# A change to a kernel

A Trainium2 kernel in Tile. Each change is traced through the code before it is run; then its result is given, and at the end why.

## The inputs

From the reference program:

~~~python
D_MODEL = 1024
BATCH = 1
SEQ = 1024
DEPTH = 1
GLA_HEADS = 4
GLA_DK = D_MODEL // 2 // GLA_HEADS
GLA_DV = D_MODEL // GLA_HEADS
GLA_RANK = 16
GLA_GATE_NORM = 16.0
GDN_HEADS = 8
GDN_DK = D_MODEL // GDN_HEADS
GDN_DV = D_MODEL // GDN_HEADS
CONV_K = 4
CHUNK = 64
D_FF = 4 * D_MODEL
EPS = 1e-6
GLA_QK = GLA_HEADS * GLA_DK
GLA_V = GLA_HEADS * GLA_DV
GDN_QK = GDN_HEADS * GDN_DK
GDN_V = GDN_HEADS * GDN_DV
GDN_CONV_DIM = 2 * GDN_QK + GDN_V
IN_WIDTHS = (GLA_QK, GLA_QK, GLA_V, GLA_V, GLA_RANK,
             GDN_CONV_DIM, GDN_V, GDN_HEADS, GDN_HEADS,
             D_MODEL, D_MODEL)
IN_DIM = 2 * GLA_QK + 2 * GLA_V + GLA_RANK + GDN_CONV_DIM + GDN_V + 2 * GDN_HEADS + 2 * D_MODEL
kernel_name = 'hybrid_gla_gdn_gated_merge_block'
_drawn_inputs = setup_inputs
def setup_inputs(seed: int = 0) -> dict:
    key = jax.random.key(seed)
    ks = jax.random.split(key, 24)
    L, D = DEPTH, D_MODEL
    f32 = jnp.float32
    def nrm(k, shape, scale):
        return jax.random.normal(k, shape, f32) * scale
    def gain(k, n):
        return 1.0 + 0.02 * jax.random.normal(k, (L, n), f32)
    dt = jnp.exp(jax.random.uniform(ks[13], (L, GDN_HEADS), f32, np.log(1e-3), np.log(1e-1)))
    return {
        'x': jax.random.normal(ks[0], (BATCH, SEQ, D), f32),
        'c': jax.random.normal(ks[1], (BATCH, D), f32),
        'ada_w': nrm(ks[2], (L, D, 6 * D), D ** -0.5),
        'ada_b': nrm(ks[3], (L, 6 * D), 0.02),
        'pre_mix_w': gain(ks[4], D),
        'post_mix_w': gain(ks[5], D),
        'pre_mlp_w': gain(ks[6], D),
        'post_mlp_w': gain(ks[7], D),
        'w_in': nrm(ks[8], (L, D, IN_DIM), D ** -0.5),
        'gla_w_lr': nrm(ks[9], (L, GLA_RANK, GLA_QK), GLA_RANK ** -0.5),
        'gla_b_lr': nrm(ks[10], (L, GLA_QK), 0.1),
        'gla_onorm_w': gain(ks[11], GLA_DV),
        'gdn_conv_w': nrm(ks[12], (L, CONV_K, GDN_CONV_DIM), CONV_K ** -0.5),
        'gdn_a_log': jnp.log(jax.random.uniform(ks[14], (L, GDN_HEADS), f32, 1.0, 16.0)),
        'gdn_dt_bias': dt + jnp.log(-jnp.expm1(-dt)),
        'gdn_onorm_w': gain(ks[15], GDN_DV),
        'w_branch_gla': nrm(ks[16], (L, GLA_V, D), GLA_V ** -0.5),
        'w_branch_gdn': nrm(ks[17], (L, GDN_V, D), GDN_V ** -0.5),
        'w_out': nrm(ks[18], (L, D, D), D ** -0.5),
        'mlp_w1': nrm(ks[19], (L, D, D_FF), D ** -0.5),
        'mlp_w2': nrm(ks[20], (L, D_FF, D), D_FF ** -0.5),
    }
def setup_inputs(seed=0):
    import zlib
    import numpy as np
    out = dict(_drawn_inputs(seed))
    spreads = {}
    factors = {'pre_mix_w': 3.241,
     'post_mix_w': 4.996,
     'pre_mlp_w': 19.06,
     'post_mlp_w': 24.034,
     'gla_onorm_w': 31.208,
     'gdn_onorm_w': 32.409,
     'gla_b_lr': 3.012}
    for name, (base, spread) in spreads.items():
        noise = np.random.default_rng([zlib.crc32(name.encode()), seed]).standard_normal(out[name].shape)
        drawn = base * np.exp(spread * noise) if base else spread * noise
        out[name] = __import__('jax').numpy.asarray(drawn.astype(out[name].dtype))
    for name, factor in factors.items():
        out[name] = (out[name] * factor).astype(out[name].dtype)
    return out
~~~

## The kernel

This version passes the check below. Parts that the changes do not touch are left out, as marked.

~~~python
from contextlib import ExitStack, nullcontext
import concourse.bass as bass
import concourse.tile as tile
from concourse import mybir
from concourse.masks import make_identity
from concourse._compat import with_exitstack
F32 = mybir.dt.float32
F32R = mybir.dt.float32r
I32 = mybir.dt.int32
U32 = mybir.dt.uint32
AF = mybir.ActivationFunctionType
ALU = mybir.AluOpType
# ... lines 13 to 16 left out
NT = 8
# ... lines 18 to 37 left out
def block_kernel(ctx: ExitStack, tc: tile.TileContext, x, c, ada_w, ada_b, pre_mix_w, post_mix_w,
# ... lines 39 to 50 left out
    dr = ctx.enter_context(tc.tile_pool(name="dr", bufs=1, space=DRAM))
    V, A, G, T = engines = [InOrder(tc, e) for e in (nc.vector, nc.scalar, nc.gpsimd, nc.tensor)]
    DMA, ST = InOrder(tc, nc.sync), nc.scalar
# ... lines 54 to 58 left out
    def t4(shape=(128, 1024), dt=F32, p="t", tag="w4"):
        return w4.tile(list(shape), dt, tag=tag, name=nm(p), bufs=tag_bufs[tag])
# ... lines 61 to 64 left out
    def dump(name, src, dst=None):
        if dbg and name in dbg:
            DMA.dma_start(dbg[name] if dst is None else dst(dbg[name]), src)
# ... lines 68 to 91 left out
        A.activation(t, ps, AF.Tanh, scale=0.5)
# ... lines 93 to 96 left out
        A.activation(dst, src, AF.Tanh, scale=0.5)
# ... lines 98 to 101 left out
    strict = (*engines, DMA)
# ... lines 103 to 114 left out
    for i in range(NT):
        xt = t4(p="x")
        DMA.dma_start(xt, x[i * 128:(i + 1) * 128, :])
# ... lines 118 to 147 left out
    bm1 = cp.tile([128, 8], F32, name="bm1")
    def load_w(w, c0, n=256):
        raw = rp.tile([128, 8, n], F32, tag="raw", name=nm("raw"))
        last["dma"] = DMA.dma_start(raw, w[:, c0:c0 + n].rearrange("(k p) c -> p k c", p=128)).ins
        return raw
    araw, raws0 = {}, {}
    def ada_load(p):
        for kp in range(4):
            r_ = araw[(p, kp)] = t4((128, 2, 2, 256), p="araw", tag=("hd" if p == 0 else ("sl", "wt")[kp // 2] if p == 1 else "w4"))
            for s_ in range(2):
                DMA.dma_start(r_[:, :, s_, :], ada_w[kp * 256:(kp + 1) * 256, s_ * 1024 + p * 256:s_ * 1024 + (p + 1) * 256]
                              .rearrange("(k p) c -> p k c", p=128))
    ada_load(0)
    raw_k = load_w(w_in, C_DK)
    for (o, c0) in ((0, C_LR), (16, C_BETA)):
        DMA.dma_start(raw_lba[:, :, o:o + 16], w_in[:, c0:c0 + 16].rearrange("(k p) c -> p k c", p=128))
    for p in range(1, 4):
        ada_load(p)
    raws0[C_DK + 256] = load_w(w_in, C_DK + 256)
    ssq = cp.tile([128, 8], F32, name="ssq")
    sc = cp.tile([128, 8], F32, name="sc")
    sct = cp.tile([128, 8], F32, name="sct")
    sc32 = one[:, 128:384].rearrange("p (k m) -> p k m", k=8)
    xT = [t4(p="xT") for _ in range(8)]
    def x_sq(i):
        A.activation(xT[i], xs[i], AF.Square, accum_out=ssq[:, i:i + 1])
    def x_root(i0, n):
        v = small(n, "xv")
        V.tensor_scalar(v, ssq[:, i0:i0 + n], 1.0 / D, EPS, ALU.mult, ALU.add)
        return rsqrt(v, n)
    def x_scale(i0, n, r):
        for i in range(n):
            V.tensor_scalar(xs[i0 + i], xs[i0 + i], r[:, i:i + 1], None, ALU.mult)
    def x_tr(i, ds):
        for d in ds:
            T.transpose(banks[d][:, i % 4 * 128:(i % 4 + 1) * 128], xs[i][:, d * 128:(d + 1) * 128], ident)
    def x_copy(E, g, d):
        h_ = slice(g * 512, (g + 1) * 512)
        (A.copy if E is A else V.tensor_copy)(xT[d][:, h_], banks[d])
    accs, pac, pcol = {}, {}, {}
    def ada_pe(p):
        pac[p] = pat()
        for k in range(8):
            j = k % 4 * 32
            T.matmul(pac[p][j:j + 32, :], sc32[:, k, :], araw[(p, k // 2)][:, k % 2].rearrange("p a b -> p (a b)"),
                     start=(k < 4), stop=(k >= 4))
    def ada_out(p):
        accs[p] = t4((128, 512), p="acc")
        A.copy(accs[p], pac[p])
    def ada_fin(p):
        pcol[p] = pat()
        for i in range(4):
            T.matmul(pcol[p][:, i:i + 1], accs[p][:, i * 128:(i + 1) * 128], ones[:, 0:1], start=True, stop=True)
    def ada_cols(p):
        d = slice(2 * p, 2 * p + 2)
        V.tensor_tensor(am1[:, d], pcol[p][:, 2:4], premix[:, d], ALU.mult)
        V.tensor_tensor(am1[:, d], am1[:, d], bm1[:, d], ALU.add)
        V.tensor_tensor(sh1[:, d], pcol[p][:, 0:2], adab[:, d], ALU.add)
    hH, hL, hs = [None] * 8, [None] * 8, [None] * 8
    h_d = [dr.tile([2, 128, 1024], F32, name=f"h_d{i}") for i in range(4)]
    def high(p):
        for d in (2 * p, 2 * p + 1):
            hH[d] = t4(dt=F32R, p="hH")
            for c_ in (slice(0, 512), slice(512, 1024)) if d == 0 else (slice(0, 1024),):
                A.activation(hH[d][:, c_], xT[d][:, c_], AF.Identity, scale=am1[:, d:d + 1], bias=sh1[:, d:d + 1])
    def low(p):
        for d in (2 * p, 2 * p + 1):
# ... lines 215 to 221 stand in the diff
            t = L[k] if lo else H[k]
            return t[:, hf * 512:(hf + 1) * 512]
        return get
    h_rhs = rhs_full(hH, hL)
    def warm(ap, n):
        for _ in range(n):
            T.transpose(ap, ident, ident)
    cols, ps, ps2 = pat(), pmt(), pmt()
    banks = [ps[:, 0:512], ps[:, 512:1024], ps2[:, 0:512], ps2[:, 512:1024], pat(), pat(), pat(), None]
    for i in (0, 1):
        x_sq(i)
    x_scale(0, 2, x_root(0, 2))
    for i in (0, 1):
        x_tr(i, range(7))
    warm(cols[:, 384:512], 12)
    T.transpose(cols[:, :95], vt, ident[:95, :95])
    T.transpose(cols[:, 128:224], cvt, ident[:96, :96])
    warm(cols[:, 384:512], 4)
    for i in (2, 3):
        x_sq(i)
    x_scale(2, 2, x_root(2, 2))
    V.tensor_copy(vcol, cols[:, :95])
    V.tensor_scalar(ccol, cols[:, 128:224], 0.5, None, ALU.mult)
    V.tensor_scalar(vcol[:, 92:95], vcol[:, 92:95], 0.5, None, ALU.mult)
    ccl, adab, premix, premlp = vcol[:, 0:8], vcol[:, 8:56], vcol[:, 56:64], vcol[:, 64:72]
    blr, gon, don = vcol[:, 88:92], vcol[:, 92:94], vcol[:, 94:95]
    V.scalar_tensor_tensor(bm1, adab[:, 8:16], 1.0, premix, ALU.add, ALU.mult)
    for i in (2, 3):
        x_tr(i, range(7))
    banks[7] = pat()
    warm(banks[7][:, 384:512], 16)
    for i in range(4):
        x_tr(i, (7,))
    for i in range(4, 8):
        x_sq(i)
    r4 = x_root(4, 4)
    sigmoid(sct, ccl, V)
    V.tensor_mul(sc, ccl, sct)
    V.tensor_copy(sc32[:, :, 0], sc)
    x_scale(4, 4, r4)
    for d in range(8):
        x_copy(A, 0, d)
    ps, ps2 = pmt(), pmt()
    banks = [ps[:, 0:512], ps[:, 512:1024], ps2[:, 0:512], ps2[:, 512:1024], pat(), pat(), None, None]
    for i in range(4, 8):
        x_tr(i, (0, 1, 4, 5, 2, 3))
    ada_pe(0)
    for d, E in ((0, A), (4, V), (1, A), (5, V), (2, V), (3, V)):
        x_copy(E, 1, d)
    ada_out(0)
    wk = [[t4((128, 8, 128), F32R, "w0", "wt") for _ in range(2)] for _ in range(2)]
    A.copy(wk[0][0], raw_k[:, :, 0:128])
    ada_fin(0)
    ada_cols(0)
    banks[6:8] = [pat(), pat()]
    for i in range(4, 8):
        x_tr(i, (6, 7))
    high(0)
    A.copy(wk[1][0], raw_k[:, :, 128:256])
    wS = t4((128, 8, 64), F32R, "wS", "wt")
    A.copy(wS[:, :, 0:32], raw_lba)
    for d in (6, 7):
        x_copy(A, 1, d)
    late_loads()
    clock = [0]
    agenda = []
    def at(dt, fn):
        agenda.append((clock[0] + dt, len(agenda) + uid[0] * 100000, fn))
        agenda.sort(key=lambda e: e[:2])
        uid[0] += 1
# ... lines 292 to 302 left out
    def conv_w_tile(raw_ap, shape, tag="wt", E=G, src=None):
        wH = t4(shape, F32R, "wH", tag)
        wL = t4(shape, F32R, "wL", tag)
        A.copy(wH, raw_ap)
# ... lines 307 to 314 left out
    def mm3(ps_ap, wh, wl, xh, xl, first, end):
        T.matmul(ps_ap, wh, xh, start=first, stop=False)
        T.matmul(ps_ap, wh, xl, start=False, stop=False)
        last["pe"] = T.matmul(ps_ap, wl, xh, start=False, stop=end).ins
# ... lines 319 to 329 left out
    def conv_w_later(raw_ap, shape, dh, dl, src=None):
        w = [None, None]
        def high():
            w[0] = t4(shape, F32R, "wH", "wt")
            A.copy(w[0], raw_ap)
# ... lines 335 to 344 left out
    def splits():
# ... lines 346 to 349 left out
        for e, (w, c0, n, kt, E) in enumerate(plan):
            raw = early.pop(e) if e > first else load_raw(w, c0, n)
            if e < 3:
                for i in range(2):
                    part = raw[:, :, i * 128:(i + 1) * 128]
                    yield conv_w_later(part, (128, 8, 128), *E) if e or i else conv_w_tile(part, (128, 8, 128), E=V)
            elif type(E) is tuple:
                if e + 1 < len(plan):
                    at(E[1] + 1, lambda: load(e + 1))
                yield conv_w_later(raw, (128, 8, 128), *E)
            elif kt == 4:
                yield [conv_w_tile(raw[:, 4 * i:4 * i + 4, :], (128, 4, 256), E=E) for i in range(2)]
            else:
                for i in range(n // 128):
                    yield conv_w_tile(raw[:, :, i * 128:(i + 1) * 128], (128, 8, 128), E=E)
        yield None
# ... lines 366 to 372 left out
        ps = pmt()
# ... lines 374 to 377 left out
    def dense_n(n, rhs):
        for _ in range(n):
            yield dense_b(rhs)
    def first_tiles():
# ... lines 382 to 432 left out
        for hf in range(2):
            A.copy(sb2[:, hf * 512:(hf + 1) * 512], pl[hf][0:64, :])
# ... lines 435 to 515 left out
                V.tensor_copy(dst, z["ps"][:, i * 64:(i + 1) * 64])
# ... lines 517 to 541 left out
        A.activation(y, ps, AF.Copy, scale=ccol[:, 3 * 24 + 8 + h:3 * 24 + 8 + h + 1])
# ... lines 543 to 562 left out
    def token_sums(sq, dst, dt, add=0.0):
# ... lines 564 to 570 left out
        def total():
# ... lines 572 to 578 left out
        at(dt + 6, total)
# ... lines 580 to 586 left out
    def key_head(h, k, on, tr, sq, ex, gram, times_):
# ... lines 588 to 592 left out
        def squares(hf):
# ... lines 594 to 600 left out
            A.copy(z["tok"][:, hf * 512:(hf + 1) * 512], pt)
# ... lines 602 to 616 left out
        def spill():
# ... lines 618 to 620 left out
            DMA.dma_start(xv[0], a3[0:64, :, 0:64])
            DMA.dma_start(xv[1], a3[64:128, :, 64:128])
            DMA.dma_start(a21_d[h], a3[0:64, :, 64:128])
        on(tr[0], lambda: DMA.dma_start(kT_d[h], k))
# ... lines 625 to 630 left out
        on(sq[1] + 1, lambda: DMA.dma_start(kt_d[h], z["tok"]))
        on(ex[1] + 1, lambda: DMA.dma_start(Dt_d[h], Dk[h]))
        on(times_[1] + 1, spill)
        if h > 3:
            on(ex[0] - 8, lambda: load_decay(h))
            on(ex[0] - 3, lambda: mask_decay(h))
    def key_norms():
        V.tensor_scalar(ssK, ssK, EPS, None, ALU.add)
        r = rsqrt(ssK, 64)
        V.tensor_mul(rbC, r, betaC)
        V.scalar_tensor_tensor(nbrC, rbC, -1.0, r, ALU.mult, ALU.mult)
        V.scalar_tensor_tensor(beC, beC, -1.0, r, ALU.mult, ALU.mult)
        n2 = nbrC.rearrange("p (t e) -> p e t", e=2)
        V.tensor_copy(nbrX[64:128], n2[64:128, 0])
        V.tensor_copy(nbrX[0:64], n2[64:128, 1])
        ps = pat()
        T.transpose(ps[0:64, 0:128], nbrC, ident)
        T.transpose(ps[0:64, 128:256], beC, ident)
        nb = t4((128, 256), p="nbr")
        V.tensor_copy(nb[0:64], ps[0:64, 0:256])
        ST.dma_start(be_d.rearrange("h (t q) -> (h t) q", q=128), nb[0:64, 0:128])
        ST.dma_start(ner_d.rearrange("h (t q) -> (h t) q", q=128), nb[0:64, 128:256])
    A_d = dr.tile([128, 32, 32], F32, name="A_d")
    B_d = dr.tile([128, 32, 32], F32, name="B_d")
    def solve():
        X = [t4((128, 32, 32), p="X") for _ in range(2)]
        nb = small(64, "nb", bufs=1)
        lo, hi = slice(0, 32), slice(32, 64)
        sides = (lo, hi)
        with tc.issue_after(last["dma"]):
            DMA.dma_start(nb, be_d.rearrange("h (u q) -> (h u) q", q=64))
        for e, c_ in enumerate(sides):
            with tc.issue_after(last["dma"]):
                DMA.dma_start(X[e], X_d[:, c_, c_])
        yield
        for e, c_ in enumerate(sides):
            V.tensor_mul(X[e], X[e], nb[:, c_].unsqueeze(1).to_broadcast([128, 32, 32]))
            G.affine_select(out=X[e], in_=X[e], compare_op=ALU.is_gt, fill=0.0, base=0,
                            pattern=[[-1, 32], [1, 32]], channel_multiplier=0)
        yield
        tmp = t4((128, 2, 512), p="Xt")
        for j in range(1, 31):
            n = 31 - j
            tv = [tmp[:, e, :j * n].rearrange("p (a b) -> p a b", a=j) for e in range(2)]
            for e in range(2):
                V.tensor_mul(tv[e], X[e][:, j, j + 1:].unsqueeze(1).to_broadcast([128, j, n]),
                             X[e][:, 0:j, j:j + 1].to_broadcast([128, j, n]))
            for e in range(2):
                V.tensor_add(X[e][:, 0:j, j + 1:], X[e][:, 0:j, j + 1:], tv[e])
            yield
        zero, ut, vs = [t4((128, 32, 32), p="Xs") for _ in range(3)]
        G.memset(zero, 0.0)
        for e in range(2):
            G.affine_select(out=X[e], in_=X[e], compare_op=ALU.not_equal, fill=1.0, base=0,
                            pattern=[[-1, 32], [1, 32]], channel_multiplier=0)
        yield
        A.copy(ut, X[0].rearrange("p a j -> p j a"))
        V.tensor_tensor(vs, X[1], nb[:, hi].unsqueeze(2).to_broadcast([128, 32, 32]), ALU.mult)
        for e, c_ in enumerate(sides):
            ST.dma_start(U_d[:, c_, c_], X[e])
        ST.dma_start(U_d[:, hi, lo], zero)
        yield
        ST.dma_start(A_d, ut)
        ST.dma_start(B_d, vs)
        sa, su, sv_ = [t4((128, 32, 32), p="Xs") for _ in range(3)]
        for q in range(4):
            DMA.dma_start(sa[32 * q:32 * q + 32], X_d[:, lo, hi].rearrange("(g q) j i -> q j g i", q=4)[q])
        yield
        for t, src in ((su, A_d), (sv_, B_d)):
            for q in range(4):
                DMA.dma_start(t[32 * q:32 * q + 32], src.rearrange("(g q) j a -> q j g a", q=4)[q])
        yield
# ... lines 703 to 719 stand in the diff
    Ub = []
    oa_d = [dr.tile([2, 128, 1024], F32, name=f"oa_d{i}") for i in range(4)]
    od_d = [dr.tile([2, 128, 1024], F32, name=f"od_d{i}") for i in range(4)]
    def gdn_head(h, then=None):
        begin = clock[0]
        def on(t, fn):
            at(begin + t - clock[0], fn)
        U = Ub[h % 2]
        ud = U_d[h * 16:(h + 1) * 16].rearrange("(t e) j i -> e j t i", e=2)
        DMA.dma_start(U[0:64, :, 0:64], ud[0])
        DMA.dma_start(U[64:128, :, 64:128], ud[1])
        a21 = sm.tile([64, 8, 64], F32, tag="a21", name=nm("a21"), bufs=1)
        DMA.dma_start(a21, a21_d[h])
        uw = t4((128, 16, 64), p="uw")
        t11, yn, u22 = uw[0:64, 0:8, :], uw[:, 8:12, :], uw[0:64, 12:16, :]
        DMA.dma_start(u22, ud[1].rearrange("j (t e) i -> e j t i", e=2)[1])
        kT, Dt = t4(p="kT", tag="sl"), t4(p="Dt", tag="hd")
        DMA.dma_start(kT, kT_d[h])
        DMA.dma_start(Dt, Dt_d[h])
        def u1():
            lo, hi = slice(0, 32), slice(32, 64)
            for a_ in (lo, hi):
                for b_ in (lo, hi):
                    V.transpose(t11[b_, :, a_], U[a_, :, b_])
        halves = (slice(64, 128), slice(0, 64))
        def u2():
            py = pat()
            for t in range(NT):
                T.matmul(py[halves[t % 2], t // 2 * 64:t // 2 * 64 + 64], a21[:, t, :], t11[:, t, :], start=True, stop=True)
            on(11, lambda: V.tensor_tensor(yn, r3(py[:, 0:256], 4), colb(nbrX[:, h * 4:h * 4 + 4], 4, 64), ALU.mult))
        def u3():
            pu = [pat(), pat()]
            for t in range(NT):
                rows, cols = halves[t % 2], halves[1 - t % 2]
                T.matmul(pu[t % 2][cols, t // 2 * 64:t // 2 * 64 + 64], yn[rows, t // 2, :],
                         u22[:, t // 2, :] if t % 2 else U[64:128, t, 64:128], start=True, stop=True)
            for e in range(2):
                A.copy(U.rearrange("p (t e) q -> p e t q", e=2)[0:64, e, :, 64:128], r3(pu[e][halves[1 - e], 0:256], 4))
        def conv_silu(ps, ct, t, late=0):
            y, u = t4(p="cv"), {}
            A.activation(y, ps, AF.Copy, scale=ccol[:, 3 * 24 + ct:3 * 24 + ct + 1])
            def tap(s_):
                V.scalar_tensor_tensor(y[:, s_:], ps[:, :S - s_], ccol[:, (3 - s_) * 24 + ct:(3 - s_) * 24 + ct + 1],
                                       y[:, s_:], ALU.mult, ALU.add)
            def tanh():
                u["t"] = t4(p="si")
                A.activation(u["t"], y, AF.Tanh)
            t += late
            for s_ in (1, 2, 3):
                on(t + s_, lambda s_=s_: tap(s_))
            on(t + 4, tanh)
            on(t + 6 - late, lambda: V.scalar_tensor_tensor(y, u["t"], 1.0, y, ALU.add, ALU.mult))
            return y
        on(7, u1)
        on(10, u2)
        on(13, u3)
        psq = dense_b(h_rhs)
        q = conv_silu(psq, h, 8)
        vq = small(8, "vq")
        z = {}
        def att(hf):
            if not hf:
                z["att"] = t4(p="attT")
            pt = pat()
            for i in range(4):
                sl = slice((hf * 4 + i) * 128, (hf * 4 + i + 1) * 128)
                T.matmul(pt[:, i * 128:(i + 1) * 128], kT[:, sl], q[:, sl], start=True, stop=True)
# ... lines 787 to 789 left out
            A.activation(z["qj"], q, AF.Square)
        def token_part(hf):
            if not hf:
                z["t"], z["r"] = t4(p="sqt"), small(32, "sqr", 2)
            h_ = slice(hf * 512, (hf + 1) * 512)
            V.transpose(z["t"][:, h_], z["qj"][:, h_])
            V.reduce_sum(z["r"][:, hf * 16:(hf + 1) * 16], r3(z["t"][:, h_], 16), axis=mybir.AxisListType.X)
        def token_total():
            ps = pat()
            T.matmul(ps[:, 0:32], quad.rearrange("p a b -> p (a b)"), z["r"], start=True, stop=True)
            def columns():
                for i in range(4):
                    V.tensor_scalar(vq[32 * i:32 * i + 32],
                                    ps[32 * i:32 * i + 32, 0:32].rearrange("p (t c) -> p c t", c=4)[:, i], EPS, None, ALU.add)
            on(33, columns)
        ktok, eg = t4(p="kt", tag="hd"), t4(p="eg")
        DMA.dma_start(ktok, kt_d[h])
        DMA.dma_start(eg, gc_d[h].partition_broadcast(128))
        ke = t4(p="ke")
        DMA.dma_start(ke, ner_d[h].partition_broadcast(128))
        qd = eg
        on(13, lambda: A.activation(eg, eg, AF.Exp))
        on(13, lambda: V.tensor_tensor(ke, kT, ke, ALU.mult))
        on(15, lambda: att(0))
        on(16, lambda: att(1))
        on(15, squares)
        on(15, lambda: V.tensor_tensor(qd, q, eg, ALU.mult))
        on(28, lambda: token_part(0))
        on(30, lambda: token_part(1))
        on(32, token_total)
        psv = dense_b(h_rhs)
        vv = conv_silu(psv, 16 + h, 16, 1)
        so = small(8, "so")
        c = {"st": None}
        def c0(t):
            sl = slice(t * 128, (t + 1) * 128)
            pv = c["pv"] = pat()
            T.matmul(pv[:, 0:128], vv[:, sl], ident, start=True, stop=(t == 0), is_transpose=True)
            if t:
                T.matmul(pv[:, 0:128], ke[:, sl], c["st"], start=False, stop=True)
            rs = c["rs"] = sm.tile([128, 128], F32, tag="rs", name=nm("rs"), bufs=2)
            A.activation(rs, pv[:, 0:128], AF.Copy, scale=rbC[:, h * 8 + t:h * 8 + t + 1])
        def c1(t):
            pv = c["pv"][:, 128:256]
            T.matmul(pv, U[:, t, :], c["rs"], start=True, stop=True)
            v2 = c["vn"] = sm.tile([128, 256], F32, tag="gst", name=nm("vn"), bufs=3)
            if t < NT - 1:
                A.activation(v2[:, 0:128], pv, AF.Copy, scale=ksC[:, h * 8 + t:h * 8 + t + 1])
            A.copy(v2[:, 128:256], pv)
        def c2(t):
            sl = slice(t * 128, (t + 1) * 128)
            i, hf, st, vs, vn = t % 4, t // 4, c["st"], c["vn"][:, 0:128], c["vn"][:, 128:256]
            if t < NT - 1:
                pS = c["pv"][:, 256:384]
                T.matmul(pS, ktok[:, sl], vs, start=True, stop=True)
                sn = c["st"] = sm.tile([128, 128], F32, tag="st", name=nm("st"), bufs=3)
                if t:
                    V.scalar_tensor_tensor(sn, st, decB[:, h * 8 + t:h * 8 + t + 1], pS, ALU.mult, ALU.add)
                else:
                    A.copy(sn, pS)
            if i == 0:
                c["po"] = pat()
            po = c["po"]
            T.matmul(po[:, i * 128:(i + 1) * 128], z["att"][:, sl], vn, start=True, stop=(t == 0))
            if t:
                T.matmul(po[:, i * 128:(i + 1) * 128], qd[:, sl], st, start=False, stop=True)
# ... lines 856 to 862 stand in the diff
            for t in range(hf * 4, hf * 4 + 4):
                A.activation(c["ob"][:, t * 128:(t + 1) * 128], po[:, t % 4 * 128:(t % 4 + 1) * 128], AF.Square,
                             accum_out=so[:, t:t + 1])
            A.copy(c["ob"][:, hf * 512:(hf + 1) * 512], po)
        def norm():
            V.tensor_scalar(so, so, 1.0 / 128, None, ALU.mult)
            V.scalar_tensor_tensor(so, vq, 128.0 * EPS, so, ALU.mult, ALU.add)
            c["rf"] = rsqrt(so, 8)
        def scale():
            V.tensor_tensor(r3(c["ob"]), r3(c["ob"]), colb(c["rf"], 8), ALU.mult)
        def fin(hf):
            pt, h_ = pat(), slice(hf * 512, (hf + 1) * 512)
            for i in range(4):
                t = hf * 4 + i
                T.transpose(pt[:, i * 128:(i + 1) * 128], c["ob"][:, t * 128:(t + 1) * 128], ident)
            on(53 + f_ + hf, lambda: V.scalar_tensor_tensor(sg[:, h_], pt, don, sg[:, h_], ALU.mult, ALU.mult))
            if hf:
                on(56 + f_, lambda: (DMA if h == 7 else A).dma_start(od_d[h // 2][h % 2], sg))
                dump("odT", sg, lambda t: t[h * 128:(h + 1) * 128, :])
        for t in range(NT):
            on(24 + 3 * t, lambda t=t: c0(t))
            on(25 + 3 * t, lambda t=t: c1(t))
            on(26 + 3 * t, lambda t=t: c2(t))
        if then:
            then()
        on(48 + end, norm)
        on(50 + end, scale)
        on(52 + f_, lambda: fin(0))
        on(53 + f_, lambda: fin(1))
        psg = dense_b(h_rhs)
        sg = t4(p="si")
        def gate(hf):
            h_ = slice(hf * 512, (hf + 1) * 512)
            V.scalar_tensor_tensor(sg[:, h_], sg[:, h_], 1.0, psg[:, h_], ALU.add, ALU.mult)
        if h == 7:
            A.activation(sg, psg, AF.Tanh, scale=0.5)
            gate(0)
            gate(1)
        else:
            on(26, lambda: A.activation(sg, psg, AF.Tanh, scale=0.5))
            on(27, lambda: gate(0))
            on(28, lambda: gate(1))
    smask = [None]
    gatt = []
    gates = {}
    def gla_gate(hh):
        b, m = t4(p="b"), t4(p="zm")
        def lr(hf):
            pz, hs_ = pat(), slice(hf * 512, (hf + 1) * 512)
            T.matmul(pz, wlrS[:, hh * 128:(hh + 1) * 128], lrS[:, hs_], start=True, stop=True)
            A.activation(b[:, hs_], pz, AF.Abs, bias=blr[:, hh:hh + 1])
            V.tensor_scalar(m[:, hs_], pz, blr[:, hh:hh + 1], 0.0, ALU.add, ALU.min)
        def decays():
            A.activation(b, b, AF.Exp, scale=-1.0)
            A.activation(b, b, AF.Ln, bias=1.0)
            G.tensor_tensor(m, m, b, ALU.subtract)
            V.tensor_tensor_scan(b, smask[0], m, 0.0, ALU.mult, ALU.add)
            A.activation(m, b, AF.Exp, scale=1.0 / 16)
            A.activation(b, b, AF.Exp, scale=-1.0 / 16)
            dec = small(16, "gdec")
            V.tensor_copy(dec, m.rearrange("p (t q) -> p t q", q=64)[:, :, 63])
            gates[hh] = m, b, dec
        at(1, lambda: lr(0))
        at(2, lambda: lr(1))
        at(3, decays)
    def gla_head(hh):
# ... lines 929 to 944 left out
        def scores(hf):
# ... lines 946 to 957 left out
            A.copy(atH[:, a_], at_[:, a_])
            V.tensor_tensor(atL[:, a_], at_[:, a_], atH[:, a_].bitcast(F32), ALU.subtract)
            if hf:
# ... lines 961 to 964 left out
                A.copy(qH, qd)
                V.tensor_tensor(qL, qd, qH.bitcast(F32), ALU.subtract)
        def ktr(hf):
# ... lines 968 to 972 left out
            A.copy(kst[:, k_], pt)
# ... lines 974 to 980 left out
        for g in range(2):
# ... lines 982 to 993 left out
            A.copy(vtile, r3(ps, 4))
            V.tensor_tensor(vlow, r3(ps, 4), vtile.bitcast(F32), ALU.subtract)
            vts.append((vtile, vlow))
        ob = [t4((128, 4, 256), p="go") for _ in range(2)]
# ... lines 998 to 1000 left out
        def state(t):
# ... lines 1002 to 1010 left out
            A.copy(sts[:, t % 2, 0], sn)
            V.tensor_tensor(sts[:, t % 2, 1], sn, sts[:, t % 2, 0].bitcast(F32), ALU.subtract)
        def step(t):
# ... lines 1014 to 1025 left out
            if e:
# ... lines 1027 to 1029 left out
                A.copy(ob[t // 4][:, t % 4 - 1:t % 4 + 1, :], po.rearrange("p (t q) -> p t q", t=2))
# ... lines 1031 to 1043 left out
        def fin(ft, g, half):
# ... lines 1045 to 1049 left out
                return
            s_ = sg[ft][:, g * 512:(g + 1) * 512]
            V.scalar_tensor_tensor(s_, pt, gon[:, ft:ft + 1], s_, ALU.mult, ALU.mult)
            if g:
                at(2, lambda: ST.dma_start(oa_d[hh][ft], sg[ft]))
                dump("oaT", sg[ft], lambda t: t[(hh * 2 + ft) * 128:(hh * 2 + ft + 1) * 128, :])
        def fin_pe(ft, g):
            pt, s_ = pat(), sg[ft][:, g * 512:(g + 1) * 512]
            for i in range(4):
                T.transpose(pt[:, i * 128:(i + 1) * 128], ob[g][:, i, ft * 128:(ft + 1) * 128], ident)
            at(1, lambda: V.scalar_tensor_tensor(s_, pt, gon[:, ft:ft + 1], s_, ALU.mult, ALU.mult))
            if g:
                at(3, lambda: A.dma_start(oa_d[hh][ft], sg[ft]))
                dump("oaT", sg[ft], lambda t: t[(hh * 2 + ft) * 128:(hh * 2 + ft + 1) * 128, :])
        if hh < 3:
            for i, dt in enumerate((1, 3, 10, 12, 18, 20, 25, 27)):
                at(dt, lambda i=i: fin(i // 4, i // 2 % 2, i % 2))
        else:
            for i in range(4):
                at(3 + i, lambda i=i: fin_pe(i % 2, i // 2))
    sig_d = [[dr.tile([2, 128, 1024], F32, name=f"sg_d{i}_{j}") for j in range(4)] for i in range(2)]
    def branch_gate():
        for j, ps in enumerate(dense_n(8, h_rhs)):
            s_ = t4(p="sig")
            A.activation(s_, ps, AF.Tanh, scale=0.5)
            at(4, lambda s_=s_, j=j: ST.dma_start(sig_d[0][j // 2][j % 2], s_))
            yield
    gw_d = [dr.tile([1024], F32, name=f"gw_d{i}") for i in range(2)]
    ADA = ((2048, 16, 72, None), (3072, 24, None, sh2), (4096, 32, None, am2), (5120, 40, 80, None))
    adat = {}
    def ada_rest(n):
        i, k = divmod(n, 8)
        raw = t4(p="araw", tag="sl")
        with tc.issue_after(last["dma"]):
            DMA.dma_start(raw, ada_w[k * 128:(k + 1) * 128, ADA[i][0]:ADA[i][0] + 1024])
        at(8, lambda: ada_sum(i, k, raw))
    def ada_sum(i, k, raw):
        with V.behind():
            if k == 0:
                adat[i] = t4(p="aacc", tag="hd")
                V.tensor_scalar(adat[i], raw, sc[:, k:k + 1], None, ALU.mult)
            else:
                V.scalar_tensor_tensor(adat[i], raw, sc[:, k:k + 1], adat[i], ALU.mult, ALU.add)
        if k == 7:
            at(28 if i == 3 else 8, lambda: ada_total(i))
    def ada_total(i):
        _, b0, w0, dst = ADA[i]
        acc, bias, z = adat.pop(i), adab[:, b0:b0 + 8], {}
        t, r = t4(p="sqt"), small(32, "asr", 2)
        def part(hf):
            h_ = slice(hf * 512, (hf + 1) * 512)
            with V.behind():
                V.transpose(t[:, h_], acc[:, h_])
                V.reduce_sum(r[:, hf * 16:(hf + 1) * 16], r3(t[:, h_], 16), axis=mybir.AxisListType.X)
        def total():
            z["ps"] = pat()
            T.matmul(z["ps"][:, 0:32], quad.rearrange("p a b -> p (a b)"), r, start=True, stop=True)
        def columns():
            o = small(8, "gcol", 1) if dst is None else dst
            for c in range(4):
                q = slice(32 * c, 32 * c + 32)
                V.tensor_tensor(o[q], z["ps"][q, 0:32].rearrange("p (t c) -> p c t", c=4)[:, c], bias[q], ALU.add)
            if dst is None:
                V.tensor_tensor(o, o, vcol[:, w0:w0 + 8], ALU.mult)
                at(10, lambda: ada_row(i, o))
            elif dst is am2:
# ... lines 1116 to 1123 stand in the diff
        V.tensor_copy(row[0:8], ps[0:8, 0:128])
        ST.dma_start(gw_d[i // 3].rearrange("(r p) -> r p", p=128), row[0:8])
    cmask = cp.tile([128, 128], U32, name="cmask")
    def masks():
        causal = t4((128, 128), p="causal")
        G.memset(causal, 1.0)
        G.affine_select(out=causal, in_=causal, compare_op=ALU.is_ge, fill=0.0, base=0,
                        pattern=[[1, 128]], channel_multiplier=-1)
        G.tensor_copy(cmask, causal)
    sb_lba, *keys = first_tiles()
    masks()
    raws0[C_DK + 512] = load_w(w_in, C_DK + 512)
    gates_small(sb_lba)
    begin = clock[0]
    def on(t, fn):
        at(begin + t - clock[0], fn)
    on(6, lambda: raws0.__setitem__(C_DK + 768, load_w(w_in, C_DK + 768)))
    on(22, lambda: raws0.__setitem__(C_MA, load_w(w_in, C_MA)))
    z1 = {}
    on(2, lambda: z1.__setitem__("t", key_tanh(keys[1])))
    on(3, lambda: key_silu(keys[1], z1["t"]))
    key_head(0, keys[0], on, (2, 4), (3, 5), (19, 21), (21, 22), (22, 23))
    key_head(1, keys[1], on, (6, 10), (7, 11), (23, 23), (23, 23), (24, 24))
    for h, ps in enumerate(dense_n(6, h_rhs), 2):
        e_ = clock[0] - begin
        y, z_ = key_copy(h, ps), {}
        for s_ in (1, 2, 3):
            on(e_ + s_, lambda h=h, ps=ps, y=y, s_=s_: key_tap(h, ps, y, s_))
        on(e_ + 4, lambda y=y, z_=z_: z_.__setitem__("t", key_tanh(y)))
        on(e_ + 5, lambda y=y, z_=z_: key_silu(y, z_["t"]))
        ends = {2: ((27, 29), (29, 30), (30, 31)), 3: ((31, 31), (31, 31), (32, 32))}.get(
            h, ((e_ + 11, e_ + 13), (e_ + 13, e_ + 14), (e_ + 14, e_ + 15)))
        key_head(h, y, on, (e_ + 9, e_ + 13), (e_ + 10, e_ + 14), *ends)
    sv = solve()
    at(17, key_norms)
# ... lines 1159 to 1165 stand in the diff
    G.memset(smask[0].rearrange("p (t q) -> p t q", q=64)[:, :, 0:1], 0.0)
    for j, _ in enumerate(branch_gate()):
        if j == 1:
            for e in strict:
                e.strict = False
        if j == 5:
            gla_gate(0)
    gatt.append(t4((128, 8, 128), p="gatt"))
    G.memset(gatt[0], 0.0)
    for n in range(32):
        at(4 + 12 * n, lambda n=n: ada_rest(n))
    for hh in range(4):
        gla_head(hh)
    for i in range(2):
        u_ = t4((128, 8, 128), p="U")
        G.memset(u_, 0.0)
        Ub.append(u_)
    for e in (T, V, A):
        e.last, e.strict = e.recent, True
    sub, add, mul = ALU.subtract, ALU.add, ALU.mult
    HALF = (slice(0, 512), slice(512, 1024))
    FULL = slice(0, 1024)
    def tt(E, o, a, b, op):
        return E.tensor_tensor(o, a, b, op)
    def pair_tile(p, tag="w4", dt=F32):
        return t4((128, 2, 512), dt, p, tag)
    def mmc(ps, w, m, start, stop, cont):
        last["pe"] = T.matmul(ps, w, m, start=start, stop=stop, skip_group_check=cont).ins
    stage0 = [0]
    def st(t, fn):
        at(stage0[0] + t - clock[0], fn)
    z_ = [[None] * 4 for _ in range(2)]
    class Branch:
        def __init__(self, i, w, o_d):
            self.i, self.w, self.o_d = i, w, o_d
            self.x, self.q, self.xo, self.wo, self.u, self.s = {}, {}, {}, {}, {}, {}
        def load_x(self, key, tag="w4"):
            ka, tb = key
            self.x[key] = []
            for kp in range(2):
                t = pair_tile("xq", tag)
                DMA.dma_start(t, self.o_d[2 * ka + kp][:, :, HALF[tb]].rearrange("f p q -> p f q"))
                self.x[key].append(t)
        def src(self, key, h):
            ka, cb = key
            c0 = cb * 512 + h * 256
            return self.w[ka * 512:(ka + 1) * 512, c0:c0 + 256].rearrange("(k p) c -> p k c", p=128)
        def load_w(self, key, ring=False):
            if ring:
                r_ = rp.tile([128, 4, 512], F32, tag="raw", name=nm("raw"))
                ka, cb = key
                DMA.dma_start(r_, self.w[ka * 512:(ka + 1) * 512, HALF[cb]].rearrange("(k p) c -> p k c", p=128))
                self.q[key] = [r_[:, :, h * 256:(h + 1) * 256] for h in range(2)]
            else:
                self.q[key] = [t4((128, 4, 256), p="wq") for _ in range(2)]
                for h in range(2):
                    DMA.dma_start(self.q[key][h], self.src(key, h))
        def add_w(self, key, other):
            for h in range(2):
                G.dma_start(self.q[key][h], self.src(other, h), accum_op=ALU.add)
        def x_sum(self, o, a, b, kp):
            tt(V, self.x[o][kp], self.x[a][kp], self.x[b][kp], sub)
        def w_sum(self, o, a, b, h):
            tt(V, self.q[o][h], self.q[a][h], self.q[b][h], sub)
        def x_cast(self, p, key, kp):
            o = self.xo[p, kp] = [pair_tile("oH", dt=F32R), pair_tile("oL", dt=F32R)]
            A.copy(o[0], self.x[key][kp])
# ... lines 1233 to 1235 left out
        def w_cast(self, p, key, h):
            o = self.wo[p, h] = [t4((128, 4, 256), F32R, "wB", "wt") for _ in range(2)]
            A.copy(o[0], self.q[key][h])
# ... lines 1239 to 1249 left out
        def load_s(self, cb, tb, h):
            s_ = self.s[cb, tb, h] = pair_tile("sl", "sl")
            DMA.dma_start(s_, sig_d[self.i][2 * cb + h][:, :, HALF[tb]].rearrange("f p q -> p f q"))
# ... lines 1253 to 1269 left out
    md = Branch(1, w_in[:, C_MD:C_MD + 1024], h_d)
# ... lines 1271 to 1326 left out
    def gla_read(p, ps, h):
        pv, u = r2(ps[h]), ga.u
        if p in ("P2", "P6", "P7"):
            y = u[p, h] = pair_tile("U", "hd" if p == "P2" else "w4")
            A.copy(y, pv)
# ... lines 1332 to 1342 left out
    def md_read(p, ps, h):
        pv, u = r2(ps[h]), md.u
        if p in ("P2", "P6", "P7"):
            y = u[p, h] = pair_tile("U", {"P2": "hd", "P6": "sl", "P7": "w4"}[p])
            A.copy(y, pv)
# ... lines 1348 to 1356 left out
        at(3, lambda: DMA.dma_start(sig_d[1][2 * cb + h][:, :, HALF[tb]].rearrange("f p q -> p f q"), y))
    mH = [[None] * 2 for _ in range(4)]
    mL = [[None] * 2 for _ in range(4)]
    def m_high(tb, kp):
        H = mH[kp][tb] = pair_tile("mH", dt=F32R)
        A.copy(H, zf(tb, kp))
# ... lines 1363 to 1369 left out
    def gdn_read(p, ps, h):
        pv, u = r2(ps[h]), gd.u
        if p in ("P2", "P6", "P7"):
            y = u[p, h] = pair_tile("U", "hd" if p == "P2" else "w4")
            A.copy(y, pv)
# ... lines 1375 to 1397 left out
        ps = None
# ... lines 1399 to 1406 left out
    def wo_load(k, ring):
        if ring:
            raw = rp.tile([128, 2, 1024], F32, tag="raw", name=nm("raw"))
            DMA.dma_start(raw, w_out[k * 128:(k + 2) * 128, :].rearrange("(k p) c -> p k c", p=128))
            wraw[k], wraw[k + 1] = raw[:, 0, :], raw[:, 1, :]
        else:
            for i in (k, k + 1):
                wraw[i] = t4(p="wor", tag="hd")
                DMA.dma_start(wraw[i], w_out[i * 128:(i + 1) * 128, :])
    def wo_high(k, tag):
        wo[k] = [t4((128, 1024), F32R, "wO", tag) for _ in range(2)]
        A.copy(wo[k][0], wraw[k])
# ... lines 1419 to 1425 left out
    for h in range(8):
        if h == 7:
            for e in (G, DMA):
# ... lines 1429 to 1447 left out
    st(G0 + 52, lambda: DMA.dma_start(gw1, gw_d[0].partition_broadcast(128)))
# ... lines 1449 to 1452 left out
    F = [[None] * 4 for _ in range(2)]
    ops = {}
    def split_op(key, src, kps=(0, 1), tag="w4"):
        for kp in kps:
            H, L = ops[key, kp] = [pair_tile("o" + key, tag, F32R) for _ in range(2)]
            A.copy(H, src[kp])
# ... lines 1459 to 1483 left out
        A.activation(xh, ps, AF.Square, accum_out=v)
# ... lines 1485 to 1508 left out
    def w_high(src):
        w = t4((128, 2, 4, 128), F32R, "w1", "wt")
        A.copy(w[:, 0], src)
# ... lines 1512 to 1530 left out
        ps = pmt()
# ... lines 1532 to 1555 left out
    def t_ops():
        b11, b21, b12, b22 = [F[hf][2 * kh:2 * kh + 2] for hf in range(2) for kh in range(2)]
        def cast(key, src, kp, tag="w4"):
            ops[key, kp] = [pair_tile("o" + key, tag, F32R) for _ in range(2)]
            A.copy(ops[key, kp][0], src[kp])
# ... lines 1561 to 1563 left out
        def steps(key, o, a, b, tag="w4"):
            if a:
                yield lambda: tt(V, o[0], a[0], b[0], sub)
                yield lambda: (tt(V, o[1], a[1], b[1], sub), cast(key, o, 0, tag))
            else:
                yield lambda: cast(key, o, 0, tag)
            yield lambda: (low(key, o, 0), cast(key, o, 1, tag))
            yield lambda: low(key, o, 1)
        for s_ in (("B22", b22, None, None, "hd"), ("T1", b12, b12, b11), ("T2", b12, b22, b12), ("T3", b11, b12, b11),
                   ("T4", b21, b21, b12)):
            yield from steps(*s_)
    todo = []
    def some(n):
        for _ in range(min(n, len(todo))):
# ... lines 1578 to 1611 left out
    for n, (g, k) in enumerate(PASS1):
# ... lines 1613 to 1616 left out
        if n == 22:
            load_pass2(0, [t4((128, 4, 256), p="raw", tag="sl") for _ in range(2)])
# ... lines 1619 to 1634 left out
        if k == 0:
# ... lines 1636 to 1638 left out
            A.copy(uy1[g][:, 0], acc1[g])
# ... lines 1640 to 1648 left out
    def banks_of(g):
        s_ = state[g] = {}
        p = [pat() for _ in range(3)] if g % 2 else [pmt()]
# ... lines 1652 to 1678 left out
    def sums_y(g):
# ... lines 1680 to 1687 left out
        sa, sb = pair_tile("sa"), pair_tile("sb")
        return [lambda: tt(V, sa[:, 0], y12, y22, add),
                lambda: (tt(V, sa[:, 1], sa[:, 0], y11, sub), tt(G, sb[:, 0], y11, y12, sub)),
                lambda: (put(1, s_["y2"]), tt(G, sb[:, 1], y21, sa[:, 1], sub)),
                lambda: put(3, sa),
# ... lines 1693 to 1712 left out
    def load_y(n):
        _, key, c = seq[n]
        H, L = yo[n] = pair_tile("yH", "w4", F32R), pair_tile("yL", "w4", F32R)
        LD.dma_start(L.bitcast(F32), y_d[c][SLOT[key]])
    def high_y(n):
        H, L = yo[n]
        A.copy(H, L.bitcast(F32))
# ... lines 1720 to 1723 left out
    def sum_w(n):
        _, key, c = seq[n]
# ... lines 1726 to 1729 left out
    def high_w(n):
        _, key, c = seq[n]
        H, L = wop[n] = pair_tile("w2", "wt", F32R), pair_tile("w2", "wt", F32R)
        A.copy(H, wb[c, WSRC[key]])
    def low_w(n):
        _, key, c = seq[n]
# ... lines 1736 to 1740 left out
    def part(ps, y, w, i, first, end, cont):
        (yH, yL), (wH, wL) = y, w
        to = slice(i * 128, (i + 1) * 128)
        for f in range(2):
            mmc(ps, yH[:, f, to], wH[:, f], first and f == 0, False, cont)
            mmc(ps, yH[:, f, to], wL[:, f], False, False, cont)
            mmc(ps, yL[:, f, to], wH[:, f], False, end and f == 1, cont)
# ... lines 1748 to 1785 left out
    yacc = [t4(p="ya") for _ in range(NT)]
    pend = {}
    def read(gi, key, i, ps):
        a_, h_ = {"P2": (i, 0), "P5": (4 + i, 1), "P3": (i, 1), "P6": (i, 1), "P7": (4 + i, 1), "P4": (4 + i, 0)}[key]
        dst = yacc[a_][:, HALF[h_]]
        if gi == 0 and key in ("P2", "P5", "P3", "P4"):
            A.copy(dst, ps)
# ... lines 1793 to 1800 left out
    def last_ops():
# ... lines 1802 to 1809 left out
        def wh(key, tag):
            H, L = wop["e", key] = pair_tile("w2", tag, F32R), pair_tile("w2", tag, F32R)
            A.copy(H, wb[c, key])
# ... lines 1813 to 1832 left out
    for n in range(len(seq)):
        gi, key, c = seq[n]
        grp = GROUPS[gi]
        first, end = c == grp[0], c == grp[-1]
        for dt, fn in due.get(n, ()):
            at(dt, fn)
        at(0, lambda n=n: stage(n, LOADY, load_y))
        at(0, lambda n=n: stage(n, 2, high_y))
        at(1, lambda n=n: stage(n, 2, low_y))
        at(1, lambda n=n: stage(n, 2, high_w))
        at(2, lambda n=n: stage(n, 2, low_w))
        at(3, lambda n=n: stage(n, 3, sum_w))
        for i in range(4):
# ... lines 1846 to 1853 left out
            part(ps, yo[n], wop[n], i, start, end, cont)
            if end and key != "P1":
                at(1, lambda gi=gi, key=key, i=i, ps=ps: read(gi, key, i, ps))
            if end and key == "P1" and gi == len(GROUPS) - 1:
# ... lines 1858 to 1861 left out
    def finish(t, ps):
        ya, jk, yg, v2, end = yacc[t], t4(p="jk"), t4(p="yg"), small(3, "fv"), t == NT - 1
        rows = slice(t * 128, (t + 1) * 128)
        if end:
            xr = t4(p="xr")
            LD.dma_start(xr, out[rows, :])
        parts = ENDS if end else [FULL]
        for i, c_ in enumerate(parts):
            tt(V, ya[:, c_], ps[i] if end else ps, ya[:, c_], add)
# ... lines 1871 to 1875 left out
        if end:
# ... lines 1877 to 1879 left out
        if not end:
# ... lines 1881 to 1883 left out
        for i, c_ in enumerate(HALF):
            V.scalar_tensor_tensor(xr[:, c_], yg[:, c_], r, xr[:, c_], ALU.mult, ALU.add)
            (ST if i else LD).dma_start(out[rows, c_], xr[:, c_])
# ... lines 1887 to 1889 left out
    for t in range(NT):
        hf, to = t // 4, slice(t % 4 * 128, t % 4 * 128 + 128)
        end = t == NT - 1
        ps = [pat() for _ in ENDS] if end else pmt()
        for i, cs in enumerate(ENDS if end else (None,)):
            for a_ in range(2):
                H, L = yo["e", YS[hf, a_]]
                for f in range(2):
                    for (lh, w_) in ((H, 0), (H, 1), (L, 0)):
                        for cf in ((cs.start // 512,) if end else (0, 1)):
                            w = wop["e", f"{a_ + 1}{cf + 1}"][w_]
                            o_, w = (ps[i], w[:, f, cs.start % 512:(cs.stop - 1) % 512 + 1]) if end else (ps[:, HALF[cf]], w[:, f])
                            T.matmul(o_[:, :cs.stop - cs.start] if end else o_, lh[:, f, to], w,
                                     start=(a_ == 0 and f == 0 and w_ == 0 and lh is H), stop=(a_ == 1 and f == 1 and lh is L))
        if end:
# ... lines 1905 to 1929 left out
~~~

## The check

Each version is built for the chip and then run in the instruction-level simulator with its race detector on. The run must end, and the outputs must be finite and agree with the reference within bounds. A version can fail by a data race, a semaphore race, a deadlock, NaN or inf, wrong values, a read of memory that it has not written, or a refusal by the build. The simulator fills memory that was never written with NaN and refuses most reads of bytes that still belong to an earlier tile. Tile gives a tile its slot at its first write; tiles of one tag take their slots in the order in which the code first writes them, while other ready work may be reordered; a deadlock over slots is found when the kernel is built.

## Change 1, to the kernel above

~~~diff
--- before.py
+++ after.py
@@ -215,7 +215,7 @@
             hs[d], hL[d] = t4(p="h"), t4(dt=F32R, p="hL")
             V.tensor_scalar(hs[d], xT[d], am1[:, d:d + 1], sh1[:, d:d + 1], ALU.mult, ALU.add)
             V.tensor_tensor(hL[d], hs[d], hH[d].bitcast(F32), ALU.subtract)
-            ST.dma_start(h_d[d // 2][d % 2], hs[d])
+            DMA.dma_start(h_d[d // 2][d % 2], hs[d])
             dump("hT", hs[d], lambda t, d=d: t[d * 128:(d + 1) * 128, :])
     def rhs_full(H, L):
         def get(k, hf, lo):
@@ -703,17 +703,15 @@
         qt, r = [t4((128, 32, 32), p="Xs") for _ in range(2)]
         def mult(o, l, rhs, g0):
             ps = pat()
-            for g in range(16):
+            for g in range(4):
                 for q in range(4):
                     p_ = slice(32 * q, 32 * q + 32)
                     T.matmul(ps[p_, g * 32:g * 32 + 32], l[p_, g0 + g, :], rhs[p_, g0 + g, :], start=True, stop=True)
-            A.copy(o[:, g0:g0 + 16, :], ps.rearrange("p (g a) -> p g a", g=16))
-        for g0 in (0, 16):
-            mult(qt, sa, su, g0)
-        yield
-        for g0 in (0, 16):
-            mult(r, qt, sv_, g0)
-        yield
+            A.copy(o[:, g0:g0 + 4, :], ps[:, 0:128].rearrange("p (g a) -> p g a", g=4))
+        for o, l, rhs in ((qt, sa, su), (r, qt, sv_)):
+            for g0 in range(0, 32, 4):
+                mult(o, l, rhs, g0)
+                yield
         for q in range(4):
             DMA.dma_start(U_d[:, lo, hi].rearrange("(g q) a c -> q a g c", q=4)[q], r[32 * q:32 * q + 32])
         yield
@@ -856,7 +854,7 @@
             if i == 3:
                 on(47 + late if hf else 35, lambda: results(hf, po))
         late, end = (7, 27) if h == 6 else (0, 0)
-        f_ = end + 2 if h == 7 else end
+        f_ = end + 6 if h == 7 else end
         def results(hf, po):
             if not hf:
                 c["ob"] = t4(p="ob")
@@ -1116,8 +1114,8 @@
                 V.scalar_tensor_tensor(am2, am2, 1.0, premlp, ALU.add, ALU.mult)
         part(0)
         at(2, lambda: part(1))
-        at(14 if i == 3 else 5, total)
-        at(15 if i == 3 else 6, columns)
+        at(14, total)
+        at(15, columns)
     def ada_row(i, g):
         ps, row = pat(), sm.tile([128, 256], F32, tag="gst", name=nm("grow"), bufs=3)[:, 0:128]
         T.transpose(ps[0:8, 0:128], g, ident)
@@ -1159,7 +1157,7 @@
     at(29, lambda: next(sv))
     for j in range(31):
         at(37 + j, lambda: next(sv, None))
-    for t in (69, 72, 76, 83, 91, 94, 97):
+    for t in (69, 72, 76, *range(83, 91), *range(91, 99), 101):
         at(t, lambda: next(sv, None))
     smask[0] = t4(p="smask")
     G.memset(smask[0], 1.0)
~~~

### Trace

1. The diff, hunk by hunk.
   - In `low`, the store of `hs[d]` to `h_d` moves from `ST` (the scalar queue) to `DMA` (the sync queue, wrapped in order).
   - In `solve`, `mult` handles 4 groups instead of 16 and copies 128 PSUM columns instead of 512. Each of the two products becomes 8 calls, with a `yield` after every call. The tiles are `qt`, `r`, `sa`, `su`, `sv_` and one `pat()` per call.
   - In `gdn_head`, `f_` for `h == 7` goes from 2 to 6, moving `fin` and the `od_d` store.
   - In `ada_total`, `total` and `columns` go to ticks 14 and 15 for every `i`.
   - The tick list that resumes `sv` changes from 7 entries to a longer list.

2. Store of `h_d`. `hs[d]` is an SBUF F32 tile written by `V.tensor_scalar`, and the destination is a [128, 1024] F32 slice of DRAM. There is no cast, so the queue is legal: the Trainium skill's DMA page ties only casts and accumulation to GpSimd. Could the later reader through `Branch(1, ..., h_d)` overtake the store? Both accesses go through the same tracked DRAM tile, and Tile supplies the completion wait for such a read after write. The race suspicion closes there.

3. Shapes in `mult`. For `g0 = 0`, g is 0..3 and q is 0..3. The output is `ps[32q:32q+32, 32g:32g+32]`, so columns 0..127 are written on all 128 partitions. The copy reads `ps[:, 0:128]` viewed as [128, 4, 32] into `o[:, 0:4, :]`. For `g0 = 16` it fills groups 16..19, and for `g0 = 28` groups 28..31. Operand index `g0 + g` peaks at 31, inside the 32-group tiles. No unwritten PSUM column is read.

4. PSUM flags. Each 32x32 product has `start=True, stop=True`, so nothing accumulates. The PSUM page says a first matmul clears bits and not data, so neighbouring columns of the bank survive. Different row tiles q write different partition quadrants, since the output rows are also `p_`. The same-bank collision between row tiles concerns one bank and quadrant, and here row tile q always meets quadrant q. Nothing wrong here.

5. Order of the two products. The outer loop finishes all 8 calls for `qt` before the first call for `r`. The call for `r` at `g0 = 0` reads `qt[p_, 0..3, :]`, written by the first call. The call at `g0 = 28` reads groups 28..31, written by the eighth. Values and order agree with the old code.

6. How many resumptions does the generator need? Segments of the old body:
   - segment 1: loads of `nb` and `X`
   - segment 2: multiply and mask
   - segments 3 to 32: the loop `for j in range(1, 31)`, 30 trips
   - segment 33: `zero` and the diagonal fill
   - segment 34: `ut`, `vs` and three stores to `U_d`
   - segment 35: stores of `A_d` and `B_d`, loads of `sa`
   - segment 36: loads of `su` and `sv_`
   - segment 37: product `qt`
   - segment 38: product `r`
   - segment 39: `DMA.dma_start(U_d[:, lo, hi]..., r[...])`

   The old calls are 1 at tick 29, 31 at ticks 37..67, and 7 from the list: 39. The count matches exactly, and the last call, at 97, issues the store.

7. The new body. Segments 1 to 36 are unchanged. The products take 2 x 8 = 16 segments, 37 to 52. The store of `r` is segment 53.

8. The new calls are 1 + 31 = 32, then 69, 72, 76 (3), `range(83, 91)` (8), `range(91, 99)` (8), and 101 (1). That is 32 + 20 = 52.
   - Tick 69 runs segment 33, 72 runs 34 and 76 runs 35.
   - Tick 83 runs segment 36, the loads of `su` and `sv_`, not a product.
   - Ticks 84..90 run segments 37..43, the first seven chunks of `qt`.
   - Tick 91 runs segment 44, the eighth chunk of `qt`.
   - Ticks 92..98 run segments 45..51, `r` chunks 0 to 6.
   - Tick 101 runs segment 52, the `r` chunk with `g0 = 28`, and stops at its `yield`.

   Segment 53 is never reached by these calls. Does creating or dropping the generator run the rest? Python does not execute code after a suspended `yield` without a resumption. No other printed line resumes `sv`; the old calls consumed all 39 segments by themselves.

9. What is left unwritten? The printed writers of `U_d` are the stores to `U_d[:, c_, c_]` for lo/lo and hi/hi, and `U_d[:, hi, lo]` from `zero`. The block `U_d[:, lo, hi]` had one printed writer, the skipped store. The declaration of `U_d` is among lines left out, and no printed line fills it.

10. Who reads the block? `gdn_head` forms `ud` from `U_d[h * 16:(h + 1) * 16]`, and `DMA.dma_start(U[0:64, :, 0:64], ud[0])` copies the whole 64x64 of the even chunks, rows 0..31 and columns 32..63 included. For h = 0 that is matrices 0, 2, ..., 14; `ud[1]` covers the odd ones. `u22` loads it again. The DRAM scratch was never written there, so these loads would read NaN. `u1` transposes `U[a_, :, b_]` for every pair into `t11`, the matmul in `u2` contracts over it, and `c1` multiplies by `U[:, t, :]`. A NaN in a contraction operand would spoil sums. This is the same for all 8 heads and on every schedule.

11. Slots of `qt` and `r`. The first write of `qt` moves from tick 91 to 84 and that of `r` from 94 to 92, still in the code's order. Their last accesses are at ticks 101 and earlier. The ring sizes are left out, and no cycle follows from the printed lines.

12. `ada_total`. `r` is written by `part(0)` and by `part(1)` at 2, read at 14, and the PSUM result is read at 15. Blocks start 8 calls of 12 ticks apart, so the next `asr` use is far away. Data order holds.

13. `f_ = 6` for `h == 7`. `fin` runs at 58 and 59, the multiply at 59 and 60, and the store of `od_d[3]` at 62. `scale` stays at 50, ahead of them. The tick at which the last branch loads `od_d[3]` is in lines left out, so this stays unproved either way.

14. Weighing. The certain fault is the one missing resumption: 52 calls for 53 segments, so the upper right block of the inverse never reaches DRAM. The read is of unwritten scratch, which could be classed as such, but DRAM scratch is NaN-filled and copied by a legal DMA within a tile that is partly written. The forecast is that the failure first shows as NaN on the way through the delta-rule heads; a refusal of the read itself is the next candidate.

Verdict before the run: it produces NaN or inf (chance of passing: 4 in 100).

### Result

The version produced NaN or inf.

~~~text
NonfiniteError: U_d_474 has 4096 nan elements, 25%
~~~

## Trying a fix

Step 8 found the fault: 52 calls for 53 segments. The message's `U_d` fits the `u22` load of step 10: 4 x 64 x 64 = 16384 elements, whose unwritten `[lo, hi]` quarter is 4096, or 25%. One resumption must follow 101.

~~~diff
--- before.py
+++ after.py
@@ -1158,5 +1158,5 @@
     for j in range(31):
         at(37 + j, lambda: next(sv, None))
-    for t in (69, 72, 76, *range(83, 91), *range(91, 99), 101):
+    for t in (69, 72, 76, *range(83, 91), *range(91, 99), 101, 102):
         at(t, lambda: next(sv, None))
     smask[0] = t4(p="smask")
~~~

The list now gives 21 calls, so 53 in all, and tick 102 issues the store of `r` after its last chunk at 101. Later `gla_head` calls likely lie between that tick and the first `gdn_head`. The store keeps `r` in its slot one tick longer, but the last products release the other operands by then. The later `od_d` store for `h == 7`, whose reader is left out, remains the larger risk. Chance of passing: 80 in 100.

The patched version passed the check.

The run confirms that 53 calls reach the store of `r` and that its readers and slots accept it at tick 102; the patched version was not run on a chip. The patch cures the fault and gives up no part of the change. The forecast's place for the first `gdn_head` was a guess at left-out lines, marked likely. The other hunks passed together, none alone. The added call need not have followed 101: by the count, one at tick 100 would leave the store to the call at 101, though that list was not run.

## Why change 1 failed

The rule comes from the code: a suspended generator does nothing until it is resumed, so its calls must be at least as many as its segments. Before the change the 39 calls met the 39 segments exactly, with no call to spare.

A chip would be harmed too. The program holds no store of the block, so every head would compute with whatever the DRAM scratch contained.

The trace in hindsight. Step 8 decided it, with the segment count of steps 6 and 7. Steps 9 and 10 carried the missing store to its readers.

Step 10 also named the `u22` load, whose size fits the message, without singling it out; its "loads it again" is too wide if read as all of `ud[1]`, since `u22` takes 4 of its 8 chunks. Step 11 rested on left-out lines for the ring sizes, and step 13 on the left-out tick at which `od_d[3]` is loaded. The patched version keeps the moved `h_d` store, the `f_` of 6 and the ticks 14 and 15, so together they are no fault in the simulator, and the doubt of step 13 is closed there. It also keeps the first writes of `qt` at 84 and `r` at 92, so its build and run close the doubt of step 11 as well.

To carry over. When a change adds `yield`s to a generator driven by a fixed list of ticks, or takes ticks from the list, count segments against `next` calls, and check that the final segment, here the store to `U_d[:, lo, hi]`, is still reached.
